# A change to a kernel

A Trainium2 kernel in Tile for eight cores. Each change is traced through the code before it is run; then its result is given, and at the end why.

## The inputs

From the reference program:

~~~python
D_MODEL = 1024
BATCH = 1
SEQ = 1024
DEPTH = 2
N_EVEN = (DEPTH + 1) // 2
N_ODD = DEPTH // 2
ALPHA = (2.0 * DEPTH) ** 0.25
BETA = (8.0 * DEPTH) ** -0.25
LN_EPS = 1e-5
CONV_DIM = D_MODEL // 2
CONV_WIDTH = 31
SGU_DIM = D_MODEL // 2
SGU_GROUPS = 4
SGU_GROUP_DIM = SGU_DIM // SGU_GROUPS
CHUNK = 128
AB_IN = 2 * CONV_DIM + 2 * SGU_DIM
AB_MIX = CONV_DIM + SGU_DIM
RWKV_HEAD = 64
RWKV_HEADS = D_MODEL // RWKV_HEAD
DECAY_LORA = 64
AAA_LORA = 64
GATE_LORA = 128
GN_EPS = 64e-5
FFN_HIDDEN = -(-8 * D_MODEL // (3 * 256)) * 256
kernel_name = 'hybrid_conv_sgu_rwkv7_deepnorm'
~~~

The reference program's inputs, by name, type and shape, before any split over the cores:

~~~text
x: bfloat16 [1, 1024, 1024]
ab_w_in: bfloat16 [1, 1024, 2048]
ab_b_in: bfloat16 [1, 2048]
conv_w: bfloat16 [1, 31, 1, 512]
conv_b: bfloat16 [1, 512]
conv_norm_g: bfloat16 [1, 512]
conv_norm_b: bfloat16 [1, 512]
sgu_norm_g: bfloat16 [1, 512]
sgu_norm_b: bfloat16 [1, 512]
sgu_w: bfloat16 [1, 4, 128, 128]
sgu_b: bfloat16 [1, 4, 128]
ab_w_out: bfloat16 [1, 1024, 1024]
ab_b_out: bfloat16 [1, 1024]
rwkv_mu: bfloat16 [1, 6, 1024]
rwkv_w_rkv: bfloat16 [1, 3, 1024, 1024]
rwkv_w0: bfloat16 [1, 1024]
rwkv_w_w1: bfloat16 [1, 1024, 64]
rwkv_w_w2: bfloat16 [1, 64, 1024]
rwkv_a0: bfloat16 [1, 1024]
rwkv_a_w1: bfloat16 [1, 1024, 64]
rwkv_a_w2: bfloat16 [1, 64, 1024]
rwkv_g_w1: bfloat16 [1, 1024, 128]
rwkv_g_w2: bfloat16 [1, 128, 1024]
rwkv_k_k: bfloat16 [1, 1024]
rwkv_k_a: bfloat16 [1, 1024]
rwkv_r_k: bfloat16 [1, 16, 64]
rwkv_ln_g: bfloat16 [1, 1024]
rwkv_ln_b: bfloat16 [1, 1024]
rwkv_w_out: bfloat16 [1, 1024, 1024]
ffn_w_in: bfloat16 [2, 1024, 5632]
ffn_w_out: bfloat16 [2, 2816, 1024]
ln_mix_g: bfloat16 [2, 1024]
ln_mix_b: bfloat16 [2, 1024]
ln_ffn_g: bfloat16 [2, 1024]
ln_ffn_b: bfloat16 [2, 1024]
~~~

## The kernel

This version passes the check below.

~~~python
import math
from contextlib import ExitStack
import ml_dtypes
import numpy as np
import concourse.bass as bass
from concourse import mybir
from concourse.kernels.custom_comms.mesh import tile_mesh_allgather_device
BF = mybir.dt.bfloat16
F32 = mybir.dt.float32
ACT = mybir.ActivationFunctionType
OP = mybir.AluOpType
AX = mybir.AxisListType
P = 128
D = 1024
KT = 8
FH = 2816
NHT = FH // P
ALPHA = 4.0 ** 0.25
LN_EPS = 1e-5
GN_EPS = 64e-5
DEC = math.exp(-0.5)
GROUPS = [list(range(8))]
_TAP = None
def input_shard_spec():
    return {}
def _consts():
    p = np.arange(P)
    cols = []
    off = {}
    def add(name, a):
        a = np.asarray(a, np.float32).reshape(P, -1)
        off[name] = (sum(c.shape[1] for c in cols), a.shape[1])
        cols.append(a)
    add("ident", np.eye(P))
    add("alphaI", ALPHA * np.eye(P))
    add("bones", (p[:, None] // 64 == p[None, :] // 64))
    add("hmask", (p[:, None] // 64 == np.arange(2)[None, :]))
    s = p % 64
    t = np.arange(64)
    strict = (s[:, None] < t[None, :]).astype(np.float32)
    incl = (s[:, None] <= t[None, :]).astype(np.float32)
    add("scmask", np.stack([incl, strict, incl], 1))
    add("cent", np.eye(P) - (p[:, None] // 64 == p[None, :] // 64) / 64.0)
    lv = []
    for C in (1, 2, 4, 8, 16, 32):
        tt = (p % 64)[:, None]
        ss = np.array([c for c in range(64) if (c // C) % 2 == 0])[None, :]
        lv.append((tt // (2 * C) == ss // (2 * C)) & ((tt // C) % 2 == 1))
    add("lvl", np.stack(lv, 1))
    add("triU", (p[:, None] // 64 == p[None, :] // 64) & (p[:, None] <= p[None, :]))
    add("id64", (p % 64)[:, None] == t[None, :])
    add("ones", np.ones((P, P)))
    return np.concatenate(cols, 1).astype(ml_dtypes.bfloat16), off
def bc(ap, axis, n):
    a = ap.unsqueeze(axis)
    shape = list(a.shape)
    shape[axis] = n
    return a.to_broadcast(shape)
def kernel(tc, ins, outs):
    with ExitStack() as es:
        _kernel(tc, ins, outs, es)
def _kernel(tc, ins, outs, es):
    nc = tc.nc
    V, A, G, T, S = nc.vector, nc.scalar, nc.gpsimd, nc.tensor, nc.sync
    def tap(name, ap):
        if _TAP is not None:
            _TAP(nc, name, ap)
    cst = es.enter_context(tc.sbuf_pool(name="cst", bufs=1))
    wp = es.enter_context(tc.sbuf_pool(name="wp", bufs=8))
    ac = es.enter_context(tc.sbuf_pool(name="ac", bufs=1))
    sm = es.enter_context(tc.sbuf_pool(name="sm", bufs=4))
    ps = es.enter_context(tc.psum_pool(name="ps", bufs=6))
    l0s = ExitStack()
    l0 = l0s.enter_context(tc.sbuf_pool(name="l0", bufs=1))
    def bank(name, dt=F32):
        return ps.tile([P, 512 if dt == F32 else 1024], dt, tag="b", name=name)
    def fbank(name, dt=F32):
        return ps.tile([P, 512 if dt == F32 else 1024], dt, tag="f", name=name, bufs=2)
    def mm(out, lhsT, rhs, start, stop):
        T.matmul(out, lhsT, rhs, start=start, stop=stop, skip_group_check=True)
    x_in = ins["x"]
    carr, coff = _consts()
    cdram = nc.inline_tensor(carr, name="consts")
    fdram = nc.inline_tensor(
        np.repeat((np.arange(8) > 0).astype(np.float32)[:, None], P, 1), name="flags"
    )
    def chunk():
        return wp.tile([P, 4096], BF, tag="w", name="wch")
    def load_rows(w, n, c0=0, c1=None):
        K = w.shape[0] // P
        per = 4096 // n
        wr = w.rearrange("(k p) n -> p k n", p=P)
        out = []
        for k0 in list(range(0, K, per))[c0:c1]:
            kn = min(per, K - k0)
            c = chunk()
            cv = c[:, 0 : kn * n].rearrange("p (k n) -> p k n", n=n)
            S.dma_start(out=cv, in_=wr[:, k0 : k0 + kn, :])
            for j in range(kn):
                out.append(cv[:, j, :])
        return out
    def load_ffn_in(i, g0=0, g1=FH // 256):
        wr = ins["ffn_w_in"][i].rearrange("(k p) n -> p k n", p=P)
        out = []
        for g in range(g0, g1):
            c = chunk()
            cv = c[:].rearrange("p (u k n) -> p u k n", u=2, n=256)
            S.dma_start(out=cv[:, 0], in_=wr[:, :, g * 256 : (g + 1) * 256])
            S.dma_start(out=cv[:, 1], in_=wr[:, :, FH + g * 256 : FH + (g + 1) * 256])
            out.append(cv)
        return out
    cs = cst.tile([P, carr.shape[1]], BF, name="cs")
    S.dma_start(out=cs[:], in_=cdram[:, :])
    def C(name):
        o, n = coff[name]
        return cs[:, o : o + n]
    ident = C("ident")
    alphaI = C("alphaI")
    ones = C("ones")
    prow1 = l0.tile([124, P], BF, name="prow1")
    A.dma_start(out=prow1[:], in_=ins["conv_w"][0, :, 0, :].rearrange("k (m p) -> (k m) p", p=P))
    wab = load_rows(ins["ab_w_in"][0], 2048, 0, 1)
    pid = nc.partition_id()
    prv = (pid + 7) % 8
    xt = l0.tile([P, D], BF, name="xt")
    S.dma_start(out=xt[:], in_=x_in[0, bass.ds(pid * P, P), :])
    xh = l0.tile([32, D], BF, name="xh")
    S.dma_start(out=xh[:], in_=x_in[0, bass.ds(prv * P + 96, 32), :])
    prow0 = l0.tile([16, P], BF, name="prow0")
    A.dma_start(out=prow0[:], in_=ins["ab_b_in"].rearrange("a b -> (a b)").rearrange("(m p) -> m p", p=P))
    flag = cst.tile([P, 1], F32, name="flag")
    G.dma_start(out=flag[:], in_=fdram[bass.ds(pid, 1), :].rearrange("a p -> p a"))
    rows = l0.tile([1, 512 + 512 + 1024 + 512], BF, name="rows")
    sgw = l0.tile([P, 4, P], BF, name="sgw")
    pcol = {"ab_b_in": (0, 0)}
    pt = {}
    def tposed(name, src, n):
        b = bank("b_" + name, BF)
        T.transpose(b[:, 0:n], src, ident[0:n, 0:n])
        o = cst.tile([P, n], F32, name=name)
        V.tensor_copy(o[:], b[:, 0:n])
        return o
    def PC(nm, j, n=1):
        which, r0 = pcol[nm]
        return pt[which][:, r0 + j : r0 + j + n]
    sng = l0.tile([P, 2, 512], BF, name="sng")
    def prow(idx, names):
        t = l0.tile([P, P], BF, name=f"prow{idx}x")
        r = 0
        for nm in names:
            src = ins[nm]
            src = src.rearrange("a b c -> (a b c)") if len(src.shape) == 3 else src.rearrange("a b -> (a b)")
            n = src.shape[0] // P
            S.dma_start(out=t[r : r + n, :], in_=src.rearrange("(m p) -> m p", p=P))
            pcol[nm] = (idx, r)
            r += n
        return t, r
    S.dma_start(out=rows[0:1, 0:512], in_=ins["ab_b_in"][0:1, 1536:2048])
    wab += load_rows(ins["ab_w_in"][0], 2048, 1, 4)
    S.dma_start(out=rows[0:1, 512:1024], in_=ins["conv_b"][0:1, :])
    S.dma_start(out=sgw[:], in_=ins["sgu_w"][0].rearrange("g t s -> t g s"))
    S.dma_start(out=rows[0:1, 2048:2560], in_=ins["sgu_b"].rearrange("a g t -> a (g t)"))
    wabo = load_rows(ins["ab_w_out"][0], D)
    prow2, n2 = prow(1, ("conv_norm_g", "conv_norm_b", "ln_mix_g", "ln_mix_b", "ln_ffn_g", "ln_ffn_b"))
    S.dma_start(out=sng[:, 0, :], in_=ins["sgu_norm_g"][0:1, :].to_broadcast([P, 512]))
    S.dma_start(out=sng[:, 1, :], in_=ins["sgu_norm_b"][0:1, :].to_broadcast([P, 512]))
    S.dma_start(out=rows[0:1, 1024:2048], in_=ins["ab_b_out"][0:1, :])
    wi0 = load_ffn_in(0, 0, 2)
    prow3, n3 = prow(2, ("rwkv_mu", "rwkv_k_k", "rwkv_k_a", "rwkv_r_k", "rwkv_ln_g", "rwkv_ln_b"))
    w1 = cst.tile([P, KT, 256], BF, name="w1")
    w2 = cst.tile([65, 2, D], BF, name="w2")
    gw2 = cst.tile([P, D], BF, name="gw2")
    S.dma_start(out=w1[:, :, 0:64], in_=ins["rwkv_w_w1"][0].rearrange("(k p) n -> p k n", p=P))
    S.dma_start(out=w1[:, :, 64:128], in_=ins["rwkv_a_w1"][0].rearrange("(k p) n -> p k n", p=P))
    S.dma_start(out=w1[:, :, 128:256], in_=ins["rwkv_g_w1"][0].rearrange("(k p) n -> p k n", p=P))
    wi0 += load_ffn_in(0, 2, FH // 256)
    S.dma_start(out=w2[0:64, 0, :], in_=ins["rwkv_w_w2"][0])
    S.dma_start(out=w2[0:64, 1, :], in_=ins["rwkv_a_w2"][0])
    S.dma_start(out=w2[64:65, 0, :], in_=ins["rwkv_w0"][0:1, :])
    S.dma_start(out=w2[64:65, 1, :], in_=ins["rwkv_a0"][0:1, :])
    wo0 = load_rows(ins["ffn_w_out"][0], D)
    xT = l0.tile([P, KT, 160], BF, name="xT0")
    bx = [bank("bx0", BF), bank("bx1", BF)]
    for k in range(KT):
        T.transpose(bx[k // 4][:, (k % 4) * P : (k % 4 + 1) * P], xt[:, k * P : (k + 1) * P], ident)
    bh = bank("bh", BF)
    for k in range(KT):
        T.transpose(bh[:, k * 32 : (k + 1) * 32], xh[:, k * P : (k + 1) * P], ident[0:32, 0:32])
    dum = cst.tile([P, 1], F32, name="dum")
    dum2 = cst.tile([P, 1], F32, name="dum2")
    V.memset(dum[:], 0.0)
    def preload(f):
        return A.activation(dum2[:], dum[:], f)
    preload(ACT.Gelu_apprx_tanh)
    for h in range(2):
        (V.tensor_copy if h == 0 else A.copy)(
            xT[:, 4 * h : 4 * h + 4, 32:160], bx[h][:, 0:512].rearrange("p (k t) -> p k t", t=P))
    V.tensor_copy(xT[:, :, 0:32], bh[:, 0:256].rearrange("p (k t) -> p k t", t=32))
    cwT = tposed("cwT", prow1[:], 124)
    pt[0] = tposed("p0", prow0[:], 16)
    diag = l0.tile([P, 4, 31, P], BF, name="diag")
    for m in range(4):
        for k in range(31):
            sc = cwT[:, k * 4 + m : k * 4 + m + 1]
            if m < 2:
                V.tensor_scalar(diag[:, m, k, :], ident, sc, None, OP.mult)
            elif m == 2 or k >= 18:
                A.activation(diag[:, m, k, :], ident, ACT.Copy, scale=sc)
            else:
                G.tensor_scalar(diag[:, m, k, :], ident, sc, None, OP.mult)
    hb = cst.tile([P, 4], F32, name="hb")
    V.tensor_scalar(hb[:], PC("ab_b_in", 4, 4), 0.5, None, OP.mult)
    nhalf = cst.tile([P, 1], F32, name="nhalf")
    V.memset(nhalf[:], -0.5)
    for g in range(4):
        G.affine_select(sgw[:, g, :], sgw[:, g, :], pattern=[[-1, P]], compare_op=OP.is_ge,
                        fill=0.0, base=0, channel_multiplier=1)
    def ln_stats(pieces):
        st = sm.tile([P, 6 * len(pieces)], F32, tag="st", name="st")
        for i, pc in enumerate(pieces):
            V.bn_stats(st[:, 6 * i : 6 * i + 6], pc)
        mv = sm.tile([P, 2], F32, tag="mv", name="mv")
        V.bn_aggr(mv[:], st[:])
        rs = sm.tile([P, 1], F32, tag="rs", name="rs")
        ve = sm.tile([P, 1], F32, tag="ve", name="ve")
        V.tensor_scalar(ve[:], mv[:, 1:2], LN_EPS, None, OP.add)
        G.tensor_tensor(rs[:], ve[:], nhalf[:], OP.pow)
        return mv, rs
    def ln_full(po, gname, layer, nm):
        mv, rs = ln_stats([po[0][:], po[1][:]])
        nb = sm.tile([P, 1], F32, tag="nb", name="nb")
        V.scalar_tensor_tensor(nb[:], mv[:, 0:1], -1.0, rs[:], OP.mult, OP.mult)
        xhat = ac.tile([P, D], BF, tag="xhat", name="xhat" + nm)
        V.tensor_scalar(xhat[:, 0:512], po[0][:], mv[:, 0:1], rs[:], OP.subtract, OP.mult)
        A.activation(xhat[:, 512:1024], po[1][:], ACT.Identity, bias=nb[:], scale=rs[:])
        return xhat
    def ln_transpose(xhat, gname, layer, nm):
        xTn = ac.tile([P, KT, P], BF, tag="xTs", bufs=2, name="xT" + nm)
        bb = [bank("bl0", BF), bank("bl1", BF)]
        for k in range(KT):
            T.transpose(bb[k // 4][:, (k % 4) * P : (k % 4 + 1) * P], xhat[:, k * P : (k + 1) * P], ident)
        for k in range(KT):
            src = bb[k // 4][:, (k % 4) * P : (k % 4 + 1) * P]
            g, b = PC(gname + "_g", layer * 8 + k), PC(gname + "_b", layer * 8 + k)
            if k < 4:
                V.tensor_scalar(xTn[:, k, :], src, g, b, OP.mult, OP.add)
            else:
                A.activation(xTn[:, k, :], src, ACT.Identity, bias=b, scale=g)
        return xTn
    def out_proj(po, aT_, w, K, xTn, off=0, bias=None):
        split = K - 4
        for k in range(split):
            for n in range(2):
                mm(po[n][:], aT_[:, k, :], w[k][:, n * 512 : (n + 1) * 512], k == 0, False)
        for n in range(2):
            for k in range(split, K):
                mm(po[n][:], aT_[:, k, :], w[k][:, n * 512 : (n + 1) * 512], k == 0, False)
            if bias is not None:
                mm(po[n][:], ones[0:1, :], bias[0:1, n * 512 : (n + 1) * 512], False, False)
            for k in range(4 * n, 4 * n + 4):
                mm(po[n][:, (k % 4) * P : (k % 4 + 1) * P], xTn[:, k, off : off + P], alphaI, False, k % 4 == 3)
    def ffn(i, xTn, wi, wo):
        hT = ac.tile([P, NHT, P], BF, tag="hT", name=f"hT{i}")
        for g in range(FH // 256):
            b = bank("bf")
            for u in range(2):
                for m in range(2):
                    o = b[:, (u * 2 + m) * P : (u * 2 + m + 1) * P]
                    for k in range(KT):
                        mm(o, wi[g][:, u, k, m * P : (m + 1) * P], xTn[:, k, :], k == 0, k == KT - 1)
            sg = sm.tile([P, 256], BF, tag="sg", name="sg")
            A.activation(sg[:], b[:, 0:256], ACT.Silu)
            V.tensor_tensor(hT[:, 2 * g : 2 * g + 2, :].rearrange("p a t -> p (a t)"), sg[:], b[:, 256:512], OP.mult)
        po = [bank("bo0"), bank("bo1")]
        out_proj(po, hT, wo, NHT, xTn)
        return po
    pa = [bank(f"pa{i}") for i in range(3)]
    pu = bank("pu")
    pv = bank("pv")
    for k in range(KT):
        for i in range(8):
            mm(pa[i // 3][:, (i % 3) * 160 : (i % 3) * 160 + 160], wab[k][:, i * P : (i + 1) * P],
               xT[:, k, :], k == 0 and i % 3 == 0, k == KT - 1)
        for m in range(4):
            mm(pu[:, m * P : (m + 1) * P], wab[k][:, 1024 + m * P : 1024 + (m + 1) * P], xT[:, k, 32:160],
               k == 0 and m == 0, k == KT - 1)
        mm(pv[:], xT[:, k, 32:160], wab[k][:, 1536:2048], k == 0, False)
    mm(pv[:], ones[0:1, :], rows[0:1, 0:512], False, True)
    yT = l0.tile([P, 4, 160], BF, name="yT")
    for m in range(4):
        th = sm.tile([P, 160], BF, tag="th", name="th")
        i = 4 + m
        A.activation(th[:], pa[i // 3][:, (i % 3) * 160 : (i % 3) * 160 + 160], ACT.Tanh, bias=hb[:, m : m + 1], scale=0.5)
        av = sm.tile([P, 160], BF, tag="av", name="av")
        V.tensor_scalar(av[:], pa[m // 3][:, (m % 3) * 160 : (m % 3) * 160 + 160], PC("ab_b_in", m), 0.5, OP.add, OP.mult)
        V.scalar_tensor_tensor(yT[:, m, :], th[:], 1.0, av[:], OP.add, OP.mult)
    V.tensor_scalar(yT[:, :, 0:32], yT[:, :, 0:32], flag[:], None, OP.mult)
    vg = l0.tile([P, 512], F32, name="vg")
    A.activation(vg[:], pv[:], ACT.Gelu_apprx_tanh)
    uT = l0.tile([P, 4, P], BF, name="uT")
    for m in range(4):
        A.activation(uT[:, m, :], pu[:, m * P : (m + 1) * P], ACT.Gelu_apprx_tanh, bias=PC("ab_b_in", 8 + m))
    tap("yT", yT[:])
    pc = bank("pc")
    for m in range(4):
        for k in range(31):
            mm(pc[:, m * P : (m + 1) * P], yT[:, m, 2 + k : 130 + k], diag[:, m, k, :], k == 0 and m == 0, False)
    mm(pc[:], ones[0:1, :], rows[0:1, 512:1024], False, True)
    bw = bank("bw", BF)
    for g in range(4):
        T.transpose(bw[:, g * P : (g + 1) * P], sgw[:, g, :], ident)
    sgT = l0.tile([P, 4, P], BF, name="sgT")
    V.tensor_copy(sgT[:], bw[:, 0:512].rearrange("p (g t) -> p g t", t=P))
    mv, rs = ln_stats([vg[:]])
    vn = l0.tile([P, 512], BF, name="vn")
    V.tensor_scalar(vn[:], vg[:], mv[:, 0:1], rs[:], OP.subtract, OP.mult)
    V.tensor_tensor(vn[:], vn[:], sng[:, 0, :], OP.mult)
    V.tensor_tensor(vn[:], vn[:], sng[:, 1, :], OP.add)
    psv = bank("psv")
    for g in range(4):
        mm(psv[:, g * P : (g + 1) * P], vn[:, g * P : (g + 1) * P], sgT[:, g, :], g == 0, False)
    for g in range(4):
        mm(psv[:, g * P : (g + 1) * P], ones[0:1, :], rows[0:1, 2048 + g * P : 2048 + (g + 1) * P], False, g == 3)
    mixT = l0.tile([P, KT, P], BF, name="mixT")
    V.tensor_tensor(mixT[:, 4:8, :].rearrange("p a t -> p (a t)"), psv[:], uT[:].rearrange("p a t -> p (a t)"), OP.mult)
    pt[1] = tposed("p2", prow2[0:n2, :], n2)
    tc.keep_in_program_order(preload(ACT.Silu))
    mv, rs = ln_stats([pc[:]])
    yn = l0.tile([P, 512], BF, name="yn")
    V.tensor_scalar(yn[:], pc[:], mv[:, 0:1], rs[:], OP.subtract, OP.mult)
    by = bank("by", BF)
    for m in range(4):
        T.transpose(by[:, m * P : (m + 1) * P], yn[:, m * P : (m + 1) * P], ident)
    for m in range(4):
        A.activation(mixT[:, m, :], by[:, m * P : (m + 1) * P], ACT.Silu, bias=PC("conv_norm_b", m), scale=PC("conv_norm_g", m))
    tap("mixT", mixT[:])
    po = [bank("bo0"), bank("bo1")]
    out_proj(po, mixT, wabo, KT, xT, 32, rows[0:1, 1024:2048])
    xhat = ln_full(po, "ln_mix", 0, "a")
    xT1 = ln_transpose(xhat, "ln_mix", 0, "a")
    tap("xT1", xT1[:])
    pt[2] = tposed("p3", prow3[0:n3, :], n3)
    w1m = cst.tile([P, KT, 256], BF, name="w1m")
    for k in range(KT):
        for (c0, c1, mi) in ((0, 64, 1), (64, 128, 4), (128, 256, 5)):
            G.tensor_scalar(w1m[:, k, c0:c1], w1[:, k, c0:c1], PC("rwkv_mu", mi * 8 + k), None, OP.mult)
    rk2 = cst.tile([P, KT, P], BF, name="rk2")
    for k in range(KT):
        G.tensor_scalar(rk2[:, k, :], C("bones"), PC("rwkv_r_k", k), None, OP.mult)
    oka = cst.tile([P, KT], F32, name="oka")
    lnb = cst.tile([P, 1], F32, name="lnb")
    G.memset(lnb[:], 2.0 ** -64)
    exb = cst.tile([P, 1], F32, name="exb")
    G.memset(exb[:], 16.0 * math.log(2.0))
    G.tensor_scalar(oka[:], PC("rwkv_k_a", 0, 8), -1.0, 1.0, OP.mult, OP.add)
    po = ffn(0, xT1, wi0, wo0)
    tc.keep_in_program_order(preload(ACT.Sigmoid))
    xhat = ln_full(po, "ln_ffn", 0, "b")
    l0s.close()
    rw = es.enter_context(tc.sbuf_pool(name="rw", bufs=1, reuse_waits="tile"))
    def t2(nm, shape=None, dt=BF):
        return rw.tile(shape or [P, KT, P], dt, tag="t2", name=nm, bufs=18)
    def t4(nm, shape, dt):
        return rw.tile(shape, dt, tag="t4", name=nm, bufs=5)
    h4 = lambda t, h: t[:, 4 * h : 4 * h + 4, :].rearrange("p a t -> p (a t)")
    id64 = C("id64")
    rec = rw.tile([1, 8, D], BF, tag="big", name="rec")
    tile_mesh_allgather_device(tc, rec[:], xhat[127:128, :], "R p f -> S p R f", replica_groups=GROUPS)
    xT2 = ln_transpose(xhat, "ln_ffn", 0, "b")
    tap("xT2", xT2[:])
    wk = load_rows(ins["rwkv_w_rkv"][0, 1], D)
    gate_t = rw.tile([1, 8], BF, name="gate_t")
    gate = S.dma_start(out=gate_t[:], in_=rec[0:1, 0, 0:8])
    with tc.issue_after(gate.ins):
        wr_ = load_rows(ins["rwkv_w_rkv"][0, 0], D)
        wv = load_rows(ins["rwkv_w_rkv"][0, 2], D)
        S.dma_start(out=gw2[:], in_=ins["rwkv_g_w2"][0])
        wro = load_rows(ins["rwkv_w_out"][0], D)
        wi1 = load_ffn_in(1)
        wo1 = load_rows(ins["ffn_w_out"][1], D)
    Tt = [rw.tile([P, 16, 64], BF, name=f"Tt{L}") for L in range(6)]
    for L in range(6):
        G.memset(Tt[L][:], 0.0)
    ABd = t4("ABd", [P, 16, 2, 64], BF)
    G.memset(ABd[:], 0.0)
    bl = bank("blora")
    for j in range(2):
        for k in range(KT):
            mm(bl[:, j * P : (j + 1) * P], w1[:, k, j * P : (j + 1) * P], xT2[:, k, :], k == 0 and j == 0, False)
    xx = t2("xx")
    V.tensor_tensor(xx[:, :, 1:P], xT2[:, :, 0 : P - 1], xT2[:, :, 1:P], OP.subtract)
    xk = t2("xk")
    for k in range(KT):
        V.scalar_tensor_tensor(xk[:, k, 1:P], xx[:, k, 1:P], PC("rwkv_mu", 16 + k), xT2[:, k, 1:P], OP.mult, OP.add)
    xr = t2("xr")
    xv = t2("xv")
    for k in range(KT):
        A.activation(xr[:, k, 1:P], xx[:, k, 1:P], ACT.Copy, scale=PC("rwkv_mu", k))
    for k in range(KT):
        G.tensor_scalar(xv[:, k, 1:P], xx[:, k, 1:P], PC("rwkv_mu", 24 + k), None, OP.mult)
    prw = t2("prow", [P, D])
    V.tensor_copy(prw[0:1, :], rec[0:1, bass.ds(prv, 1), :].rearrange("p a f -> p (a f)"))
    bp = bank("bp")
    for k in range(KT):
        mm(bp[:, k : k + 1], prw[0:1, k * P : (k + 1) * P], ones[0:1, 0:1], k == 0, k == KT - 1)
    pcl = rw.tile([P, KT], F32, name="pcl")
    V.tensor_tensor(pcl[:], bp[:, 0:KT], PC("ln_ffn_g", 0, 8), OP.mult)
    V.tensor_tensor(pcl[:], pcl[:], PC("ln_ffn_b", 0, 8), OP.add)
    V.scalar_tensor_tensor(xx[:, :, 0:1], pcl[:].unsqueeze(2), flag[:], xT2[:, :, 0:1], OP.mult, OP.subtract)
    tap("xx", xx[:])
    def col0(o, mi):
        t = sm.tile([P, KT, 1], F32, tag="c0", name="c0")
        V.tensor_tensor(t[:], xx[:, :, 0:1], PC("rwkv_mu", mi * 8, 8).unsqueeze(2), OP.mult)
        V.tensor_tensor(o[:, :, 0:1], t[:], xT2[:, :, 0:1], OP.add)
    col0(xk, 2)
    V.tensor_tensor(xr[:, :, 1:P], xr[:, :, 1:P], xT2[:, :, 1:P], OP.add)
    col0(xr, 0)
    G.tensor_tensor(xv[:, :, 1:P], xv[:, :, 1:P], xT2[:, :, 1:P], OP.add)
    col0(xv, 3)
    for j in range(2):
        for k in range(KT):
            mm(bl[:, j * P : (j + 1) * P], w1m[:, k, j * P : (j + 1) * P], xx[:, k, :], False, k == KT - 1)
    l1 = rw.tile([65, 2, P], BF, name="l1")
    V.memset(l1[64:65, :, :], 1.0)
    A.activation(l1[0:64, 0, :], bl[0:64, 0:P], ACT.Tanh)
    A.activation(l1[0:64, 1, :], bl[64:128, 0:P], ACT.Copy)
    gs = rw.tile([P, P], BF, name="gs")
    A.activation(gs[:], bl[:, P : 2 * P], ACT.Sigmoid)
    def project(w, xm, h, evac, bk=bank):
        b = bk("bpj")
        for j in range(4):
            m = 4 * h + j
            for k in range(KT):
                mm(b[:, j * P : (j + 1) * P], w[k][:, m * P : (m + 1) * P], xm[:, k, :], k == 0, k == KT - 1)
        evac(h, b)
    kT = t2("kT")
    kkr = t2("kkr")
    sq = t2("sq")
    rn = t4("rn", [P, KT, P], F32)
    kk = t2("kk")
    aT = t2("aT")
    kam = t2("kam")
    def ev_k(h, b):
        for j in range(4):
            m = 4 * h + j
            V.tensor_scalar(kkr[:, m, :], b[:, j * P : (j + 1) * P], PC("rwkv_k_k", m), None, OP.mult)
        V.tensor_tensor(h4(sq, h), h4(kkr, h), h4(kkr, h), OP.mult)
        A.copy(h4(kT, h), b[:])
    sg_ = t2("sgd", [P, D])
    for n in range(2):
        b = bank("bzw")
        mm(b[:], l1[:, 0, :], w2[:, 0, n * 512 : (n + 1) * 512], True, True)
        A.activation(sg_[:, n * 512 : (n + 1) * 512], b[:], ACT.Sigmoid)
    for h in range(2):
        b = bank("bza")
        for j in range(4):
            m = 4 * h + j
            mm(b[:, j * P : (j + 1) * P], w2[:, 1, m * P : (m + 1) * P], l1[:, 1, :], j == 0, j == 3)
        asig = A.activation(h4(aT, h), b[:], ACT.Sigmoid)
    for m in range(KT):
        G.tensor_scalar(kam[:, m, :], aT[:, m, :], PC("rwkv_k_a", m), oka[:, m : m + 1], OP.mult, OP.add)
    tap("aT", aT[:])
    project(wk, xk, 0, ev_k)
    ep = rw.tile([P, 16, 66], BF, name="ep")
    em = t2("em", [P, 16, 64])
    V.memset(ep[:, :, 0:1], 1.0)
    with tc.issue_after(asig.ins):
        for h in range(2):
            b = bank("bcum")
            for j in range(4):
                m = 4 * h + j
                mm(b[:, j * P : (j + 1) * P], sg_[:, m * P : (m + 1) * P], C("triU"), j == 0, j == 3)
            b3 = b[:].rearrange("p (a t) -> p a t", t=64)
            A.activation(em[:, 8 * h : 8 * h + 8, :], b3, ACT.Exp, scale=DEC)
            lex = A.activation(ep[:, 8 * h : 8 * h + 8, 1:65], b3, ACT.Exp, scale=-DEC)
    with tc.issue_after(lex.ins):
        preload(ACT.Sqrt)
    project(wk, xk, 1, ev_k)
    with tc.issue_after(lex.ins):
        for h in range(2):
            b = bank("bss")
            for j in range(4):
                mm(b[:, j * P : (j + 1) * P], C("bones"), sq[:, 4 * h + j, :], j == 0, j == 3)
            A.activation(h4(rn, h), b[:], ACT.Sqrt)
    pM = [bank("pM0"), bank("pM1")]
    pMT = [bank("pMT0"), bank("pMT1")]
    for n in range(2):
        mm(pM[n][:], ident, bc(id64, 1, 8), True, True)
        mm(pMT[n][:], ident, bc(id64, 1, 8), True, True)
    AR = t4("AR", [P, 2, 16, 64], BF)
    aem = t2("aem", [P, 16, 64])
    bt_ = t2("bt_", [P, 16, 64])
    hh = lambda t, h: t[:, 4 * h : 4 * h + 4, :].rearrange("p m (q t) -> p (m q) t", t=64)
    hs_ = lambda h: slice(8 * h, 8 * h + 8)
    for h in range(2):
        u = hs_(h)
        V.tensor_tensor(aem[:, u, :], hh(aT, h), em[:, u, :], OP.mult)
        V.reciprocal(h4(rn, h), h4(rn, h))
        V.scalar_tensor_tensor(h4(kk, h), h4(rn, h), 1e12, h4(kkr, h), OP.min, OP.mult)
        V.tensor_tensor(AR[:, 0, u, :], hh(kk, h), ep[:, u, 0:64], OP.mult)
        V.tensor_tensor(bt_[:, u, :], hh(kk, h), aem[:, u, :], OP.mult)
    tap("kk", kk[:])
    for mp in range(2):
        for par in range(2):
            b = bank("bab")
            r0 = par * 64
            for j in range(4):
                m = 4 * mp + j
                for q in range(2):
                    mq = 2 * m + q
                    mm(b[q * 64 : q * 64 + 64, j * 64 : j * 64 + 64], bt_[r0 : r0 + 64, mq, :], AR[r0 : r0 + 64, 0, mq, :], j == 0, True)
            for q in range(2):
                s = slice(q * 64, q * 64 + 64)
                dst = ABd[s].rearrange("p (j two) c t -> p two j c t", two=2)[:, par, 4 * mp : 4 * mp + 4, q, :]
                src = b[s, 0:256].rearrange("p (j t) -> p j t", t=64)
                if q == 0:
                    A.activation(dst, src, ACT.Copy, scale=-1.0)
                else:
                    V.tensor_scalar(dst, src, -1.0, None, OP.mult)
    tap("ABd", ABd[:])
    M = t2("M", [P, 16, 64])
    MT = t2("MT", [P, 16, 64])
    for t in (M, MT):
        G.tensor_copy(t[:], bc(id64, 1, 16))
    lvl = C("lvl").rearrange("p (a t) -> p a t", t=32)
    def half(ap, L, u):
        c = 1 << L
        if len(ap.shape) == 2:
            return ap.rearrange("p (a two c) -> p a two c", two=2, c=c)[:, :, u, :]
        return ap.rearrange("p h (a two c) -> p h a two c", two=2, c=c)[:, :, :, u, :]
    for L in range(6):
        for n in range(2):
            b = bank("bT")
            for j in range(8):
                h = 8 * n + j
                mm(b[:, j * 32 : j * 32 + 32].rearrange("p (a c) -> p a c", c=1 << L),
                   ABd[:, h, :, :].rearrange("p a t -> p (a t)"), half(M[:, h, :], L, 0), j == 0, True)
            V.tensor_tensor(half(Tt[L][:, hs_(n), :], L, 0),
                            b[:, 0:256].rearrange("p (h a c) -> p h a c", h=8, c=1 << L),
                            bc(lvl[:, L, :].rearrange("p (a c) -> p a c", c=1 << L), 1, 8), OP.mult)
        for n in range(2 if L < 5 else 0):
            for j in range(8):
                h = 8 * n + j
                for q in range(2):
                    s = slice(q * 64, q * 64 + 64)
                    mm(half(pM[n][s, j * 64 : j * 64 + 64], L, 0), MT[s, h, :], half(Tt[L][s, h, :], L, 0), False, True)
            A.copy(half(M[:, hs_(n), :], L, 0), half(pM[n][:].rearrange("p (h t) -> p h t", t=64), L, 0))
        for n in range(2):
            for j in range(8):
                h = 8 * n + j
                for q in range(2):
                    s = slice(q * 64, q * 64 + 64)
                    mm(half(pMT[n][s, j * 64 : j * 64 + 64], L, 1), Tt[L][s, h, :], half(MT[s, h, :], L, 1), False, True)
            (V.tensor_copy if n == 0 else A.copy)(half(MT[:, hs_(n), :], L, 1),
                                                  half(pMT[n][:].rearrange("p (h t) -> p h t", t=64), L, 1))
    tap("MT", MT[:])
    kme = t2("kme", [P, 16, 64])
    kt_ = t2("kt_", [P, 16, 64])
    for h in range(2):
        u = hs_(h)
        G.tensor_tensor(kme[:, u, :], hh(kam, h), em[:, u, :], OP.mult)
        V.tensor_tensor(kt_[:, u, :], hh(kT, h), kme[:, u, :], OP.mult)
    rT = t2("rT")
    ev_r = lambda h, b: A.copy(h4(rT, h), b[:])
    project(wr_, xr, 0, ev_r, fbank)
    project(wr_, xr, 1, ev_r, fbank)
    for h in range(2):
        V.tensor_tensor(AR[:, 1, hs_(h), :], hh(rT, h), ep[:, hs_(h), 1:65], OP.mult)
    vT = t2("vT")
    ev_v = lambda h, b: A.copy(h4(vT, h), b[:])
    project(wv, xv, 0, ev_v, fbank)
    project(wv, xv, 1, ev_v, fbank)
    vc = t2("vc", [P, 16, 64])
    for n in range(2):
        b = fbank("bv")
        for j in range(4):
            mm(b[:, j * P : (j + 1) * P], vT[:, 4 * n + j, :], C("cent"), j == 0, True)
        A.copy(vc[:, 8 * n : 8 * n + 8, :].rearrange("p a t -> p (a t)"), b[:])
    SC = rw.tile([P, 16, 3, 64], BF, tag="s8", name="SC")
    scm4 = C("scmask")
    for mp in range(4):
        for par in range(2):
            b = fbank("bsc")
            r0 = par * 64
            for j in range(2):
                m = 2 * mp + j
                for q in range(2):
                    mq = 2 * m + q
                    o = b[q * 64 : q * 64 + 64, j * 192 : j * 192 + 192]
                    mm(o[:, 0:64], bt_[r0 : r0 + 64, mq, :], AR[r0 : r0 + 64, 1, mq, :], j == 0, True)
                    mm(o[:, 64:192], kt_[r0 : r0 + 64, mq, :], AR[r0 : r0 + 64, :, mq, :], False, True)
            sc4 = SC[:, 4 * mp : 4 * mp + 4, :, :].rearrange("p (j two) x t -> p two j (x t)", two=2)[:, par]
            V.tensor_tensor(sc4, b[:, 0:384].rearrange("p (j c) -> p j c", c=192), bc(scm4, 1, 2), OP.mult)
    tap("SC", SC[:])
    X = t4("X", [P, 16, 2, 64], BF)
    et = ep[:, :, 64:65]
    bhh = t2("bhh", [P, 16, 64])
    kh = t2("kh", [P, 16, 64])
    dE = t2("dE", [P, 16, 64])
    G.tensor_tensor(bhh[:], bt_[:], et.to_broadcast([P, 16, 64]), OP.mult)
    G.tensor_tensor(kh[:], kt_[:], et.to_broadcast([P, 16, 64]), OP.mult)
    G.tensor_tensor(dE[:], bc(id64, 1, 16), et.to_broadcast([P, 16, 64]), OP.mult)
    Bh = t2("Bh", [P, 16, 64])
    Kh = t2("Kh", [P, 16, 64])
    def tok_major(src, dst):
        b = fbank("btr", BF)
        for m in range(KT):
            T.transpose(b[:, m * P : (m + 1) * P], src[:, 2 * m : 2 * m + 2, :].rearrange("p a t -> p (a t)"), ident)
        A.copy(dst, b[:].rearrange("p (h i) -> p h i", i=64))
    tok_major(AR[:, 0], X[:, :, 0, :])
    for n in range(2):
        b = fbank("bg")
        for j in range(8):
            h = 8 * n + j
            for q in range(2):
                s = slice(q * 64, q * 64 + 64)
                mm(b[s, j * 64 : j * 64 + 64], SC[s, h, 1, :], vc[s, h, :], j == 0, True)
        A.activation(X[:, 8 * n : 8 * n + 8, 1, :], b[:].rearrange("p (h i) -> p h i", i=64), ACT.Copy, scale=-1.0)
    tok_major(bhh, Bh[:])
    tok_major(kh, Kh[:])
    WU = t4("WU", [P, 16, 2, 64], BF)
    for c in range(4):
        b = bank("bwu")
        for j in range(4):
            h = 4 * c + j
            for q in range(2):
                s = slice(q * 64, q * 64 + 64)
                mm(b[s, j * P : (j + 1) * P], MT[s, h, :], X[s, h, :, :].rearrange("p a t -> p (a t)"), j == 0, True)
        (V.tensor_copy if c % 2 else A.copy)(WU[:, 4 * c : 4 * c + 4, :, :].rearrange("p h a t -> p (h a t)"), b[:])
    tap("WU", WU[:])
    A0T, A1 = (lambda t: (t[:, 0:8, :], t[:, 8:16, :]))(t2("A01", [P, 16, 64]))
    B0T, B1T = (lambda t: (t[:, 0:8, :], t[:, 8:16, :]))(t2("B01", [P, 16, 64]))
    QT = t2("QT", [P, KT, 2, 64])
    dE4 = dE[:].rearrange("p (m q) t -> p m q t", q=2)
    r3 = lambda t: t[:].rearrange("p (m t) -> p m t", t=64)
    for q in range(2):
        s = slice(q * 64, q * 64 + 64)
        bA = bank("bA")
        bB = bank("bB")
        bQ = bank("bQ")
        for m in range(KT):
            for par in range(2):
                h = 2 * m + par
                o = slice(par * 64, par * 64 + 64)
                cc = slice(m * 64, m * 64 + 64)
                if q == 0:
                    mm(bA[o, cc], Bh[s, h, :], WU[s, h, 0, :], m == 0, True)
                else:
                    mm(bA[o, cc], WU[s, h, 0, :], Bh[s, h, :], m == 0, True)
                mm(bB[o, cc], Bh[s, h, :], WU[s, h, 1, :], m == 0, False)
                mm(bB[o, cc], Kh[s, h, :], vc[s, h, :], False, True)
                mm(bQ[o, cc], WU[s, h, 0, :], SC[s, h, 0, :], m == 0, True)
        V.tensor_tensor((A0T if q == 0 else A1), dE4[:, :, q, :], r3(bA), OP.subtract)
        A.copy((B0T if q == 0 else B1T), r3(bB))
        V.tensor_tensor(QT[:, :, q, :], AR[:, 1].rearrange("p (m q) t -> p m q t", q=2)[:, :, q, :], r3(bQ), OP.subtract)
    pay = t2("pay", [P, 2, KT, 64])
    Q1p = rw.tile([P, KT, 64], BF, name="Q1p")
    bA = bank("bAt")
    bB = bank("bBt")
    bQ = bank("bQt")
    for (bb_, l_, r_) in ((bB, lambda o, m: A1[o, m, :], lambda o, m: B0T[o, m, :]),
                          (bA, lambda o, m: A0T[o, m, :], lambda o, m: A1[o, m, :]),
                          (bQ, lambda o, m: A0T[o, m, :], lambda o, m: QT[o, m, 1, :])):
        for m in range(KT):
            for par in range(2):
                o = slice(par * 64, par * 64 + 64)
                mm(bb_[o, m * 64 : m * 64 + 64], l_(o, m), r_(o, m), m == 0, True)
    V.tensor_tensor(pay[:, 1], B1T, r3(bB), OP.add)
    A.copy(pay[:, 0], r3(bA))
    A.copy(Q1p[:], r3(bQ))
    tap("pay", pay[:])
    recv = rw.tile([P, 8, D], BF, tag="big", name="recv")
    tile_mesh_allgather_device(tc, recv[:], pay[:].rearrange("p a m t -> p (a m t)"), "R p f -> S p R f", replica_groups=GROUPS)
    Yl = t2("Yl", [P, 2, 512])
    for par in range(2):
        bY = bank("bYl")
        for m in range(KT):
            h = 2 * m + par
            cc = slice(m * 64, m * 64 + 64)
            for q in range(2):
                s = slice(q * 64, q * 64 + 64)
                mm(bY[s, cc], SC[s, h, 0, :], WU[s, h, 1, :], m == 0, False)
                mm(bY[s, cc], SC[s, h, 2, :], vc[s, h, :], False, True)
        A.copy(Yl[:, par, :], bY[:])
    pY = [bank("pY0"), bank("pY1")]
    for par in range(2):
        mm(pY[par][:], ident, Yl[:, par, :], True, False)
    for par in range(2):
        o = slice(par * 64, par * 64 + 64)
        for m in range(KT):
            cc = slice(m * 64, m * 64 + 64)
            mm(pY[par][64:128, cc], QT[o, m, 1, :], B0T[o, m, :], False, False)
    gT = t2("gT")
    for h in range(2):
        b = bank("bgt")
        for j in range(4):
            mm(b[:, j * P : (j + 1) * P], gw2[:, (4 * h + j) * P : (4 * h + j + 1) * P], gs[:], j == 0, True)
        A.copy(h4(gT, h), b[:])
    k2 = t2("k2")
    rkp = t2("rkp")
    G.tensor_tensor(k2[:], kT[:], kam[:], OP.mult)
    G.tensor_tensor(rkp[:], rT[:], k2[:], OP.mult)
    bon = t2("bon")
    for h in range(2):
        b = bank("bbn")
        for j in range(4):
            mm(b[:, j * P : (j + 1) * P], rk2[:, 4 * h + j, :], rkp[:, 4 * h + j, :], j == 0, True)
        V.tensor_tensor(h4(bon, h), b[:], h4(vT, h), OP.mult)
    G1 = t2("G1")
    G2 = t2("G2")
    for m in range(KT):
        G.tensor_scalar(G1[:, m, :], gT[:, m, :], PC("rwkv_ln_g", m), None, OP.mult)
        V.scalar_tensor_tensor(G2[:, m, :], bon[:, m, :], PC("rwkv_ln_b", m), gT[:, m, :], OP.add, OP.mult)
    Sall = rw.tile([P, 8, KT, 64], BF, tag="s8", name="Sall")
    V.memset(Sall[:, 0], 0.0)
    rv = recv[:].rearrange("p r (a m t) -> p r a m t", a=2, t=64)
    V.tensor_copy(Sall[:, 1], rv[:, 0, 1])
    for rr in range(1, 7):
        for n in range(2):
            b = bank("bs")
            for j in range(4):
                m = 4 * n + j
                for par in range(2):
                    o = slice(par * 64, par * 64 + 64)
                    mm(b[o, j * 64 : j * 64 + 64], rv[o, rr, 0, m, :], Sall[o, rr, m, :], j == 0, True)
            V.tensor_tensor(Sall[:, rr + 1, 4 * n : 4 * n + 4, :], b[:, 0:256].rearrange("p (m t) -> p m t", t=64), rv[:, rr, 1, 4 * n : 4 * n + 4, :], OP.add)
    Sin = rw.tile([P, KT, 64], BF, name="Sin")
    V.tensor_copy(Sin[:].rearrange("p m t -> p (m t)"), Sall[:, bass.ds(pid, 1), :, :].rearrange("p a m t -> p (a m t)"))
    tap("Sin", Sin[:])
    for par in range(2):
        o = slice(par * 64, par * 64 + 64)
        for m in range(KT):
            cc = slice(m * 64, m * 64 + 64)
            mm(pY[par][0:64, cc], QT[o, m, 0, :], Sin[o, m, :], False, True)
            mm(pY[par][64:128, cc], Q1p[o, m, :], Sin[o, m, :], False, True)
    ynt = t2("ynt", [P, KT, 2, 64])
    rsg = rw.tile([P, 2, 8], F32, name="rsg")
    for par in range(2):
        y3 = pY[par][:].rearrange("p (m i) -> p m i", i=64)
        ysq = sm.tile([P, 8, 64], F32, tag="ysq", bufs=2, name="ysq")
        A.activation(ysq[:], y3, ACT.Square)
        ss = sm.tile([P, 8], F32, tag="ss", name="ss")
        V.tensor_reduce(ss[:], ysq[:], AX.X, OP.add)
        V.tensor_scalar(ss[:], ss[:], 1.0 / 64, GN_EPS, OP.mult, OP.add)
        A.activation(rsg[:, par, :], ss[:], ACT.Sqrt)
        V.reciprocal(rsg[:, par, :], rsg[:, par, :])
    for par in range(2):
        y3 = pY[par][:].rearrange("p (m i) -> p m i", i=64)
        V.tensor_tensor(ynt[:, :, par, :], y3, bc(rsg[:, par, :], 2, 64), OP.mult)
    tc.keep_in_program_order(preload(ACT.Silu))
    tap("ynt", ynt[:])
    zT = t2("zT")
    for h in range(2):
        b = bank("bz2", BF)
        for j in range(4):
            m = 4 * h + j
            T.transpose(b[:, j * P : (j + 1) * P], ynt[:, m, :, :].rearrange("p a t -> p (a t)"), ident)
        zf = zT[:, 4 * h : 4 * h + 4, :].rearrange("p a t -> p (a t)")
        V.tensor_tensor(zf, b[:, 0:512], G1[:, 4 * h : 4 * h + 4, :].rearrange("p a t -> p (a t)"), OP.mult)
        V.tensor_tensor(zf, zf, G2[:, 4 * h : 4 * h + 4, :].rearrange("p a t -> p (a t)"), OP.add)
    tap("zT", zT[:])
    po = [bank("bo0"), bank("bo1")]
    out_proj(po, zT, wro, KT, xT2)
    xhat = ln_full(po, "ln_mix", 1, "c")
    xT3 = ln_transpose(xhat, "ln_mix", 1, "c")
    tap("xT3", xT3[:])
    po = ffn(1, xT3, wi1, wo1)
    xhat = ln_full(po, "ln_ffn", 1, "d")
    fgb = ac.tile([P, 2, D], BF, name="fgb")
    S.dma_start(out=fgb[:, 0, :], in_=ins["ln_ffn_g"][1:2, :].to_broadcast([P, D]))
    S.dma_start(out=fgb[:, 1, :], in_=ins["ln_ffn_b"][1:2, :].to_broadcast([P, D]))
    fo = ac.tile([P, D], BF, name="fo")
    V.tensor_tensor(fo[:], xhat[:], fgb[:, 0, :], OP.mult)
    V.tensor_tensor(fo[:], fo[:], fgb[:, 1, :], OP.add)
    every = rw.tile([P, 8, D], BF, tag="big", name="every")
    tile_mesh_allgather_device(tc, every[:], fo[:], "R p f -> S p R f", replica_groups=GROUPS)
    S.dma_start(out=outs[0][0].rearrange("(r p) f -> p r f", p=P), in_=every[:])
~~~

## The check

Each version is built for the chip and then run in the instruction-level simulator with its race detector on. The run must end, and the outputs must be finite and agree with the reference within bounds. A version can fail by a data race, a semaphore race, a deadlock, NaN or inf, wrong values, a read of memory that it has not written, or a refusal by the build. The simulator fills memory that was never written with NaN and refuses most reads of bytes that still belong to an earlier tile. Tile gives a tile its slot at its first write; tiles of one tag take their slots in the order in which the code first writes them, while other ready work may be reordered; a deadlock over slots is found when the kernel is built. The race detector takes semaphore waits and drains, with what follows from them, as order. Queue order serves between TensorE's matmuls and transposes, except in the row-tile case below; on another engine it does not order a compute instruction's write after an earlier compute instruction's read, whatever the distance. It also counts as data races, when nothing orders them, two engines on one PSUM bank and 32-partition quadrant, reads included; two matmuls from different row tiles of one tiling mode into one bank and quadrant; and two Pool instructions in which different Q7 cores both read or both write the same 16 partitions, the cores being counted from each operand's start partition. A wait on an engine's compute instruction covers its earlier compute instructions. Most reads of SBUF or PSUM bytes last written under another tensor's name are refused, padding included.

## Change 1, to the kernel above

~~~diff
--- before.py
+++ after.py
@@ -69,13 +69,17 @@
     wp = es.enter_context(tc.sbuf_pool(name="wp", bufs=8))
     ac = es.enter_context(tc.sbuf_pool(name="ac", bufs=1))
     sm = es.enter_context(tc.sbuf_pool(name="sm", bufs=4))
-    ps = es.enter_context(tc.psum_pool(name="ps", bufs=6))
+    ps = es.enter_context(tc.psum_pool(name="ps", bufs=5))
     l0s = ExitStack()
     l0 = l0s.enter_context(tc.sbuf_pool(name="l0", bufs=1))
     def bank(name, dt=F32):
         return ps.tile([P, 512 if dt == F32 else 1024], dt, tag="b", name=name)
     def fbank(name, dt=F32):
-        return ps.tile([P, 512 if dt == F32 else 1024], dt, tag="f", name=name, bufs=2)
+        return ps.tile([P, 512 if dt == F32 else 1024], dt, tag="f", name=name, bufs=3)
+    def keep_warm(src, n):
+        b = fbank("warm")
+        for i in range(n):
+            mm(b[:], ident, src, True, True)
     def mm(out, lhsT, rhs, start, stop):
         T.matmul(out, lhsT, rhs, start=start, stop=stop, skip_group_check=True)
     x_in = ins["x"]
@@ -188,7 +192,7 @@
         T.transpose(bh[:, k * 32 : (k + 1) * 32], xh[:, k * P : (k + 1) * P], ident[0:32, 0:32])
     dum = cst.tile([P, 1], F32, name="dum")
     dum2 = cst.tile([P, 1], F32, name="dum2")
-    V.memset(dum[:], 0.0)
+    V.memset(dum[:], 1.0)
     def preload(f):
         return A.activation(dum2[:], dum[:], f)
     preload(ACT.Gelu_apprx_tanh)
@@ -273,7 +277,7 @@
             V.tensor_tensor(hT[:, 2 * g : 2 * g + 2, :].rearrange("p a t -> p (a t)"), sg[:], b[:, 256:512], OP.mult)
         po = [bank("bo0"), bank("bo1")]
         out_proj(po, hT, wo, NHT, xTn)
-        return po
+        return po, hT
     pa = [bank(f"pa{i}") for i in range(3)]
     pu = bank("pu")
     pv = bank("pv")
@@ -353,7 +357,7 @@
     exb = cst.tile([P, 1], F32, name="exb")
     G.memset(exb[:], 16.0 * math.log(2.0))
     G.tensor_scalar(oka[:], PC("rwkv_k_a", 0, 8), -1.0, 1.0, OP.mult, OP.add)
-    po = ffn(0, xT1, wi0, wo0)
+    po, hT0 = ffn(0, xT1, wi0, wo0)
     tc.keep_in_program_order(preload(ACT.Sigmoid))
     xhat = ln_full(po, "ln_ffn", 0, "b")
     l0s.close()
@@ -365,6 +369,7 @@
     h4 = lambda t, h: t[:, 4 * h : 4 * h + 4, :].rearrange("p a t -> p (a t)")
     id64 = C("id64")
     rec = rw.tile([1, 8, D], BF, tag="big", name="rec")
+    keep_warm(hT0[:, 0:4, :], 9)
     tile_mesh_allgather_device(tc, rec[:], xhat[127:128, :], "R p f -> S p R f", replica_groups=GROUPS)
     xT2 = ln_transpose(xhat, "ln_ffn", 0, "b")
     tap("xT2", xT2[:])
@@ -387,6 +392,7 @@
     for j in range(2):
         for k in range(KT):
             mm(bl[:, j * P : (j + 1) * P], w1[:, k, j * P : (j + 1) * P], xT2[:, k, :], k == 0 and j == 0, False)
+    keep_warm(xT2[:, 0:4, :], 9)
     xx = t2("xx")
     V.tensor_tensor(xx[:, :, 1:P], xT2[:, :, 0 : P - 1], xT2[:, :, 1:P], OP.subtract)
     xk = t2("xk")
@@ -460,7 +466,6 @@
     for m in range(KT):
         G.tensor_scalar(kam[:, m, :], aT[:, m, :], PC("rwkv_k_a", m), oka[:, m : m + 1], OP.mult, OP.add)
     tap("aT", aT[:])
-    project(wk, xk, 0, ev_k)
     ep = rw.tile([P, 16, 66], BF, name="ep")
     em = t2("em", [P, 16, 64])
     V.memset(ep[:, :, 0:1], 1.0)
@@ -474,14 +479,20 @@
             A.activation(em[:, 8 * h : 8 * h + 8, :], b3, ACT.Exp, scale=DEC)
             lex = A.activation(ep[:, 8 * h : 8 * h + 8, 1:65], b3, ACT.Exp, scale=-DEC)
     with tc.issue_after(lex.ins):
-        preload(ACT.Sqrt)
+        preload(ACT.Ln)
+    project(wk, xk, 0, ev_k)
     project(wk, xk, 1, ev_k)
     with tc.issue_after(lex.ins):
         for h in range(2):
             b = bank("bss")
             for j in range(4):
                 mm(b[:, j * P : (j + 1) * P], C("bones"), sq[:, 4 * h + j, :], j == 0, j == 3)
-            A.activation(h4(rn, h), b[:], ACT.Sqrt)
+            lln = A.activation(h4(rn, h), b[:], ACT.Ln, bias=lnb[:], scale=2.0 ** 32)
+    with tc.issue_after(lln.ins):
+        for h in range(2):
+            lex = A.activation(h4(rn, h), h4(rn, h), ACT.Exp, bias=exb[:], scale=-0.5)
+    with tc.issue_after(lex.ins):
+        preload(ACT.Sqrt)
     pM = [bank("pM0"), bank("pM1")]
     pMT = [bank("pMT0"), bank("pMT1")]
     for n in range(2):
@@ -495,7 +506,6 @@
     for h in range(2):
         u = hs_(h)
         V.tensor_tensor(aem[:, u, :], hh(aT, h), em[:, u, :], OP.mult)
-        V.reciprocal(h4(rn, h), h4(rn, h))
         V.scalar_tensor_tensor(h4(kk, h), h4(rn, h), 1e12, h4(kkr, h), OP.min, OP.mult)
         V.tensor_tensor(AR[:, 0, u, :], hh(kk, h), ep[:, u, 0:64], OP.mult)
         V.tensor_tensor(bt_[:, u, :], hh(kk, h), aem[:, u, :], OP.mult)
@@ -529,14 +539,14 @@
             return ap.rearrange("p (a two c) -> p a two c", two=2, c=c)[:, :, u, :]
         return ap.rearrange("p h (a two c) -> p h a two c", two=2, c=c)[:, :, :, u, :]
     for L in range(6):
+        b = bank("bT")
         for n in range(2):
-            b = bank("bT")
             for j in range(8):
                 h = 8 * n + j
-                mm(b[:, j * 32 : j * 32 + 32].rearrange("p (a c) -> p a c", c=1 << L),
-                   ABd[:, h, :, :].rearrange("p a t -> p (a t)"), half(M[:, h, :], L, 0), j == 0, True)
+                mm(b[:, h * 32 : h * 32 + 32].rearrange("p (a c) -> p a c", c=1 << L),
+                   ABd[:, h, :, :].rearrange("p a t -> p (a t)"), half(M[:, h, :], L, 0), h == 0, True)
             V.tensor_tensor(half(Tt[L][:, hs_(n), :], L, 0),
-                            b[:, 0:256].rearrange("p (h a c) -> p h a c", h=8, c=1 << L),
+                            b[:, n * 256 : n * 256 + 256].rearrange("p (h a c) -> p h a c", h=8, c=1 << L),
                             bc(lvl[:, L, :].rearrange("p (a c) -> p a c", c=1 << L), 1, 8), OP.mult)
         for n in range(2 if L < 5 else 0):
             for j in range(8):
@@ -566,16 +576,6 @@
     project(wr_, xr, 1, ev_r, fbank)
     for h in range(2):
         V.tensor_tensor(AR[:, 1, hs_(h), :], hh(rT, h), ep[:, hs_(h), 1:65], OP.mult)
-    vT = t2("vT")
-    ev_v = lambda h, b: A.copy(h4(vT, h), b[:])
-    project(wv, xv, 0, ev_v, fbank)
-    project(wv, xv, 1, ev_v, fbank)
-    vc = t2("vc", [P, 16, 64])
-    for n in range(2):
-        b = fbank("bv")
-        for j in range(4):
-            mm(b[:, j * P : (j + 1) * P], vT[:, 4 * n + j, :], C("cent"), j == 0, True)
-        A.copy(vc[:, 8 * n : 8 * n + 8, :].rearrange("p a t -> p (a t)"), b[:])
     SC = rw.tile([P, 16, 3, 64], BF, tag="s8", name="SC")
     scm4 = C("scmask")
     for mp in range(4):
@@ -592,6 +592,16 @@
             sc4 = SC[:, 4 * mp : 4 * mp + 4, :, :].rearrange("p (j two) x t -> p two j (x t)", two=2)[:, par]
             V.tensor_tensor(sc4, b[:, 0:384].rearrange("p (j c) -> p j c", c=192), bc(scm4, 1, 2), OP.mult)
     tap("SC", SC[:])
+    vT = t2("vT")
+    ev_v = lambda h, b: A.copy(h4(vT, h), b[:])
+    project(wv, xv, 0, ev_v, fbank)
+    project(wv, xv, 1, ev_v, fbank)
+    vc = t2("vc", [P, 16, 64])
+    for n in range(2):
+        b = fbank("bv")
+        for j in range(4):
+            mm(b[:, j * P : (j + 1) * P], vT[:, 4 * n + j, :], C("cent"), j == 0, True)
+        A.copy(vc[:, 8 * n : 8 * n + 8, :].rearrange("p a t -> p (a t)"), b[:])
     X = t4("X", [P, 16, 2, 64], BF)
     et = ep[:, :, 64:65]
     bhh = t2("bhh", [P, 16, 64])
@@ -764,7 +774,7 @@
     xhat = ln_full(po, "ln_mix", 1, "c")
     xT3 = ln_transpose(xhat, "ln_mix", 1, "c")
     tap("xT3", xT3[:])
-    po = ffn(1, xT3, wi1, wo1)
+    po, hT1 = ffn(1, xT3, wi1, wo1)
     xhat = ln_full(po, "ln_ffn", 1, "d")
     fgb = ac.tile([P, 2, D], BF, name="fgb")
     S.dma_start(out=fgb[:, 0, :], in_=ins["ln_ffn_g"][1:2, :].to_broadcast([P, D]))
~~~

### Trace

1. Hunks in order.
- PSUM pool: tag `b` goes from 6 to 5 slots and tag `f` from 2 to 3; new helper `keep_warm` writes an `f` tile.
- `dum` is set to 1.0.
- `ffn` returns `po, hT`; both callers unpack two values.
- Two `keep_warm` calls are added: 9 matmuls on `hT0[:, 0:4, :]` and 9 on `xT2[:, 0:4, :]`.
- `project(wk, xk, 0, ev_k)` moves below the `bcum` block.
- `rn` becomes Ln then Exp; `preload(Ln)` and a later `preload(Sqrt)` are placed; `V.reciprocal(rn)` goes.
- `bT` becomes one bank per level, with 32 columns for each of 16 heads.
- `vT` and `vc` move below the `SC` loop.

2. PSUM space. 5 + 3 tiles of 2 KiB make 16 KiB per partition, the whole of PSUM. The `f` tag is asked for only through `fbank`, always with `bufs=3`. It fits exactly.

3. Does any point need more than 5 live `b` banks?
- Layer 0: `pa0..2`, `pu` and `pv` take all 5. Earlier `bx0`, `bx1`, `bh`, `b_cwT` and `b_p0` are released by copies that need none of these. `pc` then needs a sixth; the readers of `pa*` (Tanh, `av`), `pu` and `pv` (Gelu) need `hb` and `pt[0]`, already made, and not `pc`. A slot therefore frees.
- `pc` stays until `yn`; with `bw`, `psv`, `b_p2` and `by` beside it the peak is 5, each released by its own reader.
- `ffn`: the `bf` tiles rotate, then `bo0`, `bo1`.

4. Layer 1. First-write order is `blora`, `bp`, `bzw`×2, `bza`×2, `bcum`×2, `bpj`×2, `bss`×2, then `pM0`, `pMT0`, `pM1`, `pMT1`. `blora` is released by the `l1` and `gs` activations, which need `bp` (through `xx` column 0) and no later bank. After the four `pM*` tiles one slot remains.
- `bab` runs four times through it; each next tile waits for the ACT and Vector readers of the last. Those readers write `ABd` and need no bank.
- `bT` at level L+1 waits for the Vector read of level L, which needs nothing held back.
- Later: `bA`, `bB`, `bQ` for q=0, then `bA`, `bB` fill 5; the second `bQ` waits for a reader of the first three. `pY0/1` leave 3 for `bgt`, `bbn`, `bs`; `bz2` comes after `ynt` has read `pY`.
No cycle over slots appears.

5. With one free bank, `bab` for par=0 and par=1 uses row tiles 0 and 64 in the same bank in turn. Queue order does not serve there. The readers `A.activation(dst, src...)` and `V.tensor_scalar(dst, src...)` wait for the par=0 matmuls, and the slot's next owner waits for both readers. The order comes from semaphores, so no row-tile conflict remains. Where a q=1 tile reuses a q=0 bank, that passes through a reader in the same way.

6. `bT` halves. Level 0, h=0: columns 0..31, start `h == 0`. Bits of the bank are cleared for all four quadrants, since `lhsT` has 128 columns. h=7 writes 224..255 and Vector reads `0:256`. h=8 writes 256..287 with start False: bits clear there, so it overwrites, as the Trainium skill's PSUM page states for a matmul without `first_mm` on clear bits. h=15 writes 480..511 and Vector reads `256:512`. Could the matmul of h=8 meet the Vector read of the first half in one bank? They touch disjoint columns of one bank and would collide if unordered. Tile tracks dependencies by bank within one tensor and puts a wait there, so the halves serialise. At L=5, c=32 and a=1: still 32 columns per head. `M` is updated only after both halves.

7. `keep_warm`. `b[:]` is [128,512] and `src` [128,4,128] is 512 columns, the same shape pairing as `mm(pM[n][:], ident, bc(id64, 1, 8), True, True)`. Both operands are bf16 in SBUF. `mm` is defined before any call runs. `hT0` lies in pool `ac`, so `l0s.close()` leaves it; `hT1` takes that slot only after the warm reads. All of `hT0[:, 0:4]` is written at g=0 and g=1. The first four blocks of `xT2` are written by the k<4 `tensor_scalar`s. Nine start=True writes overwrite the same bank in TensorE order from the full array. They cannot clear the bits of `blora`, which has its own bank.

8. The warm tiles have no reader. Could a later 64-row `bsc` matmul in that slot be unordered with them? `bsc` waits on `AR[:, 1]`, produced by Vector from `rT`, whose ACT copy waited for later TensorE matmuls. A wait on an engine's compute instruction covers its earlier compute instructions, so the order is complete.

9. The Ln path. `lnb` = 2^-64 and `exb` = 16 ln 2 are memset by Pool well before, as [P,1] fp32 tiles. Value: exp(-0.5·ln(ss·2^32 + 2^-64) + 16 ln 2) = 2^16/(2^16·√ss) = ss^-0.5. At ss=0 it is 2^32·2^16 = 2^48, finite, cut by `min 1e12` and multiplied by `kkr` = 0. The former reciprocal of √ss is therefore reproduced, and removing `V.reciprocal` is consistent. `preload(Ln)` reads `dum` = 1.0, giving 0; the zero that would have given -inf is gone. Exp in place reads and writes identical elements. Vector's `min` follows by data dependency on `rn`.

10. `issue_after` edges: bcum activations after `asig`; Ln after the first `lex`; Exp after `lln`; Sqrt preload after the last Exp. The `ev_k` copies stand outside any block, and `bss` matmuls are on another engine. `lln` needs `sq` from both projects, which need only wk, `xk` and banks. There is no cycle.

11. Moved first writes in tag `t2` (18 slots): order becomes ..., `aT`, `kam`, `em`, `kkr`, `sq`, `kT`, ... The nineteenth, `kt_`, comes when `xx`, `prw`, `sgd` and `sq` can be released. `xv` now lives until after `SC`; near `Kh` about 14 are live. `SC` reads `bt_`, `AR`, `kt_` and the constant `scmask` only, and `vc` is first read in `bg`, after its new place. `f` order `bsc` then `bpj`, `bv` has no back edge. The weight chunks of `wv` are held longer, but `SC` needs no later chunk.

12. Weighing. The riskiest new access is the second-half `bT` matmul beside the Vector read of the first half; bank-level dependency within one tensor closes it, and the clear at `h == 0` makes its values right. Slot order with 5 `b` banks was followed to the end without a cycle. The forecast is a pass.

Verdict before the run: it passes the check (chance of passing: 90 in 100).

### Result

The version passed the check.

## Why change 1 passed

A near version produced NaN or inf:

~~~text
concourse.bass_interp.WorkerFailure: Worker process crashed during simulation: 1 (exit code 1), 2 (exit code 1), 3 (exit code 1), 4 (exit code 1), 5 (exit code 1), 6 (exit code 1), 7 (exit code 1), 8 (exit code 1)
Worker 1 raised bass_rust.NonfiniteError: dt.float32@dum_242_set:[[1, 128], [1, 1]]_acted has 128 nonfinite elements, 100%
(The other workers' errors are in this exception's `raised`, and on stderr.)
~~~

From that version to this one:

~~~diff
--- before.py
+++ after.py
@@ -193,5 +193,5 @@
     dum = cst.tile([P, 1], F32, name="dum")
     dum2 = cst.tile([P, 1], F32, name="dum2")
-    V.memset(dum[:], 0.0)
+    V.memset(dum[:], 1.0)
     def preload(f):
         return A.activation(dum2[:], dum[:], f)
~~~

The easiest place to break was the new `preload(ACT.Ln)`. The helper is `A.activation(dum2[:], dum[:], f)`, so it evaluates the function on whatever `dum` holds. The kernel before the change only preloaded Gelu, Silu, Sigmoid and Sqrt, all finite at 0, so `V.memset(dum[:], 0.0)` did no harm. The natural logarithm of 0 is minus infinity.

The near version differs only in that memset. Its message names a tensor of the `dum` family, `..._acted`, shape 128 by 1, with 128 nonfinite elements, 100%: one per partition, which fits the Ln preload writing `dum2`. The message names the tensor only, but every reader of `dum` is a `preload`, and of the functions preloaded only Ln is nonfinite at 0, so the instruction is this preload. `dum2` feeds no output, yet the nonfinite result of this activation is a failure under the check. `V.memset(dum[:], 1.0)` makes the result ln 1 = 0.

The real Ln has its own guard: `bias=lnb[:], scale=2.0 ** 32` with `lnb` at 2^-64, so a zero sum gives ln(2^-64), finite. The following Exp is bounded by 2^48, and `OP.min` with 1e12 cuts it. The deciding rule, that a nonfinite result of an activation fails, comes from the check and the message; the logarithm itself is arithmetic.

On a chip. No chip run of this version is shown, and a pass in the simulator leaves that open.

The trace in hindsight. The forecast was right. Step 9 decided it: it noted that the preload reads 1.0 and that "the zero that would have given -inf is gone", which is the near version's fault. Step 12 nevertheless ranked the second-half `bT` matmul as the riskiest access; the run shows no failure there either.

Step 3 is false in "the peak is 5": `pc`, `bw`, `psv`, `b_p2` and `by` are not all live together, since `bw` is released by the copy into `sgT`, which the `psv` matmuls read, and the last reader of `pc` writes `yn`, which the `by` transposes read. The peak of needed banks is lower.

Step 11's "about 14 are live" is an estimate and too high: at the first write of `Kh` the tiles of tag `t2` still to be read are `dE`, `Bh`, `Kh`, `MT`, `vc`, `kam`, `kT`, `rT` and `vT`, nine in all. Step 12's "followed to the end" says more than step 4 shows, which passes over `bwu`, `bAt`, `bBt`, `bQt` and `bYl`. The pass settles the slot-order doubts for the build and the bank order for the simulator.

To carry over. When a change gives an existing warm-up activation a new function, check the value its dummy input holds against that function's domain, because a nonfinite result fails the check even in a tile that no output uses.
